# A change to a kernel

A Trainium2 kernel in Tile for eight cores. Each change is traced through the code before it is run; then its result is given, and at the end why.

## The inputs

From the reference program:

~~~python
D_MODEL = 1024
BATCH = 1
SEQ = 256
DEPTH = 2
N_MEM = 256
N_MIXERS = 2
N_CONV_LAYERS = (DEPTH + 1) // 2
N_NSA_LAYERS = DEPTH // 2
CONV_WIDTH = 3
NSA_HEADS = 16
NSA_HEAD_DIM = D_MODEL // NSA_HEADS
NSA_KV_GROUPS = 4
NSA_HPG = NSA_HEADS // NSA_KV_GROUPS
CMP_BLOCK = 32
CMP_STRIDE = 16
CMP_HIDDEN = 2 * NSA_HEAD_DIM
SEL_BLOCK = 64
SEL_TOPK = 16
SEL_FORCE = 1.0e4
WINDOW = 512
Q_BLOCK = 128
XATTN_HEADS = 4
XATTN_HEAD_DIM = 128
XATTN_WIDTH = XATTN_HEADS * XATTN_HEAD_DIM
MIX_WIDTH = D_MODEL + XATTN_WIDTH
CONV_IN_WIDTH = 3 * D_MODEL + XATTN_WIDTH
NSA_IN_WIDTH = (NSA_HEADS * NSA_HEAD_DIM + 6 * NSA_KV_GROUPS * NSA_HEAD_DIM
                + 3 * NSA_HEADS + XATTN_WIDTH)
FFN_HIDDEN = ((8 * D_MODEL + 3 * 256 - 1) // (3 * 256)) * 256
REL_BUCKETS = 32
REL_MAX_DIST = 128
RMS_EPS = 1e-6
NEG = -1e30
kernel_name = "hybrid_shortconv_nsa_interleaved"
_drawn_inputs = setup_float32
def setup_float32(seed: int = 0) -> dict:
    key = jax.random.key(0)
    ks = jax.random.split(key, 24)
    nrm = lambda k, shape, fan_in: jax.random.normal(k, shape, jnp.float32) * (fan_in ** -0.5)
    gain = lambda k, shape: 1.0 + 0.1 * jax.random.normal(k, shape, jnp.float32)
    return {
        "x": jax.random.normal(ks[0], (BATCH, SEQ, D_MODEL), jnp.float32),
        "mem": jax.random.normal(ks[1], (BATCH, N_MEM, D_MODEL), jnp.float32),
        "norm_mix_g": gain(ks[2], (DEPTH, D_MODEL)),
        "norm_mem_g": gain(ks[3], (DEPTH, D_MODEL)),
        "norm_ffn_g": gain(ks[4], (DEPTH, D_MODEL)),
        "norm_final_g": gain(ks[5], (D_MODEL,)),
        "w_in_conv": nrm(ks[6], (N_CONV_LAYERS, D_MODEL, CONV_IN_WIDTH), D_MODEL),
        "conv_w": nrm(ks[7], (N_CONV_LAYERS, CONV_WIDTH, D_MODEL), CONV_WIDTH),
        "w_in_nsa": nrm(ks[8], (N_NSA_LAYERS, D_MODEL, NSA_IN_WIDTH), D_MODEL),
        "cmp_pos_k": 0.1 * jax.random.normal(ks[9], (N_NSA_LAYERS, CMP_BLOCK, NSA_HEAD_DIM), jnp.float32),
        "cmp_w1_k": nrm(ks[10], (N_NSA_LAYERS, CMP_BLOCK * NSA_HEAD_DIM, CMP_HIDDEN), CMP_BLOCK * NSA_HEAD_DIM),
        "cmp_w2_k": nrm(ks[11], (N_NSA_LAYERS, CMP_HIDDEN, NSA_HEAD_DIM), CMP_HIDDEN),
        "cmp_pos_v": 0.1 * jax.random.normal(ks[12], (N_NSA_LAYERS, CMP_BLOCK, NSA_HEAD_DIM), jnp.float32),
        "cmp_w1_v": nrm(ks[13], (N_NSA_LAYERS, CMP_BLOCK * NSA_HEAD_DIM, CMP_HIDDEN), CMP_BLOCK * NSA_HEAD_DIM),
        "cmp_w2_v": nrm(ks[14], (N_NSA_LAYERS, CMP_HIDDEN, NSA_HEAD_DIM), CMP_HIDDEN),
        "rel_bias": 0.5 * jax.random.normal(ks[15], (REL_BUCKETS, NSA_HEADS), jnp.float32),
        "w_mem_kv": nrm(ks[16], (DEPTH, D_MODEL, 2 * XATTN_WIDTH), D_MODEL),
        "w_out": nrm(ks[17], (DEPTH, MIX_WIDTH, D_MODEL), MIX_WIDTH),
        "w_ffn_in": nrm(ks[18], (DEPTH, D_MODEL, 2 * FFN_HIDDEN), D_MODEL),
        "w_ffn_out": nrm(ks[19], (DEPTH, FFN_HIDDEN, D_MODEL), FFN_HIDDEN),
    }
def setup_float32(seed=0):
    import zlib
    import numpy as np
    out = dict(_drawn_inputs(seed))
    spreads = {}
    factors = {'norm_mem_g': 5.544,
     'cmp_pos_k': 64.0,
     'cmp_pos_v': 3.762,
     'cmp_w1_k': 4.014,
     'cmp_w2_k': 3.787,
     'rel_bias': 2.959}
    for name, (base, spread) in spreads.items():
        noise = np.random.default_rng([zlib.crc32(name.encode()), seed]).standard_normal(out[name].shape)
        drawn = base * np.exp(spread * noise) if base else spread * noise
        out[name] = __import__('jax').numpy.asarray(drawn.astype(out[name].dtype))
    for name, factor in factors.items():
        out[name] = (out[name] * factor).astype(out[name].dtype)
    return out
def setup_inputs():
    return {k: jnp.asarray(v).astype(jnp.bfloat16) for k, v in setup_float32(0).items()}
~~~

## The kernel

This version passes the check below.

~~~python
import math
import numpy as np
from concourse import mybir, bass
A = mybir.AluOpType
AF = mybir.ActivationFunctionType
bf = mybir.dt.bfloat16
f32 = mybir.dt.float32
NEG = -1e30
EPS = 1e-6
def input_shard_spec():
    return {}
def _onehots():
    n = np.arange(512)
    nf = np.maximum(n, 1).astype(np.float32)
    large = 16 + (np.log(nf / np.float32(16)) / np.float32(math.log(8)) * np.float32(16)).astype(np.int32)
    bucket = np.where(n < 16, n, np.minimum(large, 31))
    fwd = np.zeros((33, 512), np.float32)
    rev = np.zeros((33, 512), np.float32)
    for i in range(512):
        d = i - 256
        fwd[bucket[d] if d >= 0 else 32, i] = 1.0
        d = 255 - i
        rev[bucket[d] if d >= 0 else 32, i] = 1.0
    return np.concatenate([fwd, rev], axis=1)
class _InOrder:
    def __init__(self, tc, eng):
        self._tc, self._eng = tc, eng
    def __getattr__(self, name):
        f = getattr(self._eng, name)
        if not callable(f):
            return f
        def call(*a, **k):
            r = f(*a, **k)
            if hasattr(r, "ins"):
                self._tc.keep_in_program_order(r)
            return r
        return call
def kernel(tc, ins, outs):
    nc = tc.nc
    out = outs[0]
    G = [list(range(8))]
    import ml_dtypes
    oh_dram = nc.inline_tensor(_onehots().astype(ml_dtypes.bfloat16))
    ud = nc.dram_tensor("u_rep", [2, 128, 512], bf)
    with tc.sbuf_pool(name="sb", bufs=1) as P, tc.sbuf_pool(name="wk", bufs=2) as W2, \
            tc.psum_pool(name="ps", bufs=6) as PS, tc.psum_pool(name="pt", bufs=2) as PT:
        sb = lambda shape, dt, name: P.tile(shape, dt, name=name)
        wk = lambda shape, dt, name: W2.tile(shape, dt, name=name)
        bank = lambda: PS.tile([128, 512], f32, name="p")
        tbank = lambda: PT.tile([128, 8, 128], bf, name="t")
        T, V, S, PL, SP = (_InOrder(tc, e) for e in (nc.tensor, nc.vector, nc.scalar, nc.gpsimd, nc.sync))
        mm = T.matmul
        ex = []
        for l in range(4):
            for hf in range(2):
                rcv = sb([128, 8, 128], bf, f"rcv{l}{hf}")
                hT = sb([128, 8, 128], bf, f"hT{l}{hf}")
                ssr = sb([128, 8, 1], f32, f"ssr{l}{hf}")
                snd = sb([128, 8, 128], bf, f"snd{l}{hf}")
                hb = sb([128, 128], bf, f"hb{l}{hf}")
                ssb = sb([128, 1], f32, f"ssb{l}{hf}")
                ex.append((rcv, hT, ssr, snd, hb, ssb))
        with tc.collective(replica_groups=G, shared_outs=[t[:] for e in ex for t in e[:3]],
                           shared_ins=[t[:] for e in ex for t in e[3:]], sems=24) as cc:
            kp = lambda ap: ap.rearrange("(k p) c -> p k c", p=128)
            def load(name, ap, shape):
                t = sb(shape, bf, name)
                SP.dma_start(out=t[:], in_=ap)
                return t
            x_sb = sb([128, 2, 1024], bf, "x_sb")
            mem_sb = sb([128, 2, 1024], bf, "mem_sb")
            for t, nm in ((mem_sb, "mem"), (x_sb, "x")):
                for hf in range(2):
                    SP.dma_start(out=t[:, hf, :], in_=ins[nm][0, hf * 128:(hf + 1) * 128, :])
            ident = sb([128, 128], bf, "ident")
            PL.memset(ident[:], 1.0)
            PL.affine_select(out=ident[:], in_=ident[:], compare_op=A.is_equal, fill=0.0, base=0,
                             pattern=[[-1, 128]], channel_multiplier=1)
            identf = sb([128, 128], f32, "identf")
            PL.tensor_copy(identf[:], ident[:])
            pid = SP.partition_id()
            pidp = PL.partition_id()
            grows0 = sb([24, 128], bf, "grows0")
            grows = sb([32, 128], bf, "grows")
            grows2 = sb([32, 128], bf, "grows2")
            V.memset(grows[:], 0.0)
            oh = sb([33, 1024], bf, "oh")
            tab = sb([33, 2], bf, "tab")
            V.memset(tab[:], NEG)
            one_ = sb([128, 1], f32, "one_")
            V.memset(one_[:], 1.0)
            S.activation(one_[:], one_[:], AF.Exp)
            grp = pid // 2
            mhalf = sb([128, 4], f32, "mhalf")
            PL.memset(mhalf[:], -0.5)
            PL.memset(mhalf[:, 3:4], -1.0)
            fsc = sb([128, 2], f32, "fsc")
            PL.memset(fsc[:, 0:1], 4.0)
            PL.memset(fsc[:, 1:2], 2.0)
            nsc = sb([128, 3], f32, "nsc")
            PL.memset(nsc[:, 0:1], 1.0)
            PL.memset(nsc[:, 1:2], 4.0)
            PL.memset(nsc[:, 2:3], 128.0)
            ones = sb([128, 1], bf, "ones")
            PL.memset(ones[:], 1.0)
            vp = sb([128, 258], f32, "vp")
            PL.memset(vp[:, 0:2], 0.0)
            S.dma_start(out=grows0[0:8, :], in_=ins["norm_mix_g"][0].rearrange("(k p) -> k p", p=128))
            S.dma_start(out=grows0[8:24, :], in_=ins["norm_mem_g"].rearrange("l (k p) -> (l k) p", p=128))
            def load_wkv(l):
                t = sb([128, 8, 192], bf, f"wkv{l}")
                wm = kp(ins["w_mem_kv"][l])
                SP.dma_start(out=t[:, :, 0:128], in_=wm[:, :, bass.ds(grp * 128, 128)])
                SP.dma_start(out=t[:, :, 128:192], in_=wm[:, :, bass.ds(pid * 64 + 512, 64)])
                return t
            def load_wo(l):
                wt_ = load(f"wot{l}", ins["w_out"][l, bass.ds(pid * 128, 128), :], [128, 1024])
                wm_ = load(f"wom{l}", ins["w_out"][l, bass.ds(pid * 64 + 1024, 64), :], [64, 1024])
                return wt_, wm_
            def load_wi(l, gu):
                wf = kp(ins["w_ffn_in"][l])
                SP.dma_start(out=wfi[l][:, :, gu * 352:gu * 352 + 352], in_=wf[:, :, bass.ds(pid * 352 + 2816 * gu, 352)])
            def load_wfo(l):
                SP.dma_start(out=wfo[l][:, 0:2, :], in_=ins["w_ffn_out"][l, bass.ds(pid * 352, 256), :].rearrange("(k p) c -> p k c", p=128))
                SP.dma_start(out=wfo[l][0:96, 2, :], in_=ins["w_ffn_out"][l, bass.ds(pid * 352 + 256, 96), :])
            wns = kp(ins["w_in_nsa"][0])
            def load_wn_kv(ids):
                for i in ids:
                    dst = {0: 128, 1: 192, 2: 256, 4: 320, 3: 512, 5: 576}[i]
                    SP.dma_start(out=wn[:, :, dst:dst + 64], in_=wns[:, :, bass.ds(grp * 64 + 1024 + i * 256, 64)])
            def load_w1(i):
                nm = "kv"[i]
                SP.dma_start(out=w1[:, i], in_=ins[f"cmp_w1_{nm}"][0].rearrange("(j p) c -> p j c", p=128))
                for a in range(2):
                    SP.dma_start(out=w2[:, i, a, :], in_=ins[f"cmp_w2_{nm}"][0])
            def after(*aps):
                SP.keepalive_nop([SP.lower_ap(ap) for ap in aps])
            wcv = kp(ins["w_in_conv"][0])
            wkv = [load_wkv(0)]
            SP.dma_start(out=grows[24:27, :], in_=ins["conv_w"][0, :, bass.ds(pid * 128, 128)])
            SP.dma_start(out=grows[27:29, :], in_=ins["norm_ffn_g"][:, bass.ds(pid * 128, 128)])
            SP.dma_start(out=grows[29:30, :], in_=ins["norm_mix_g"][1:2, bass.ds(pid * 128, 128)])
            SP.dma_start(out=grows[30:31, :], in_=ins["norm_final_g"][bass.ds(pid * 128, 128)].unsqueeze(0))
            SP.dma_start(out=tab[0:32, :], in_=ins["rel_bias"][:, bass.ds(pid * 2, 2)])
            SP.dma_start(out=oh[:], in_=oh_dram[:])
            wq0 = load("wq0", wcv[:, :, bass.ds(grp * 128 + 3072, 128)], [128, 8, 128])
            wB = sb([128, 3, 8, 128], bf, "wB")
            for i in (0, 1, 2):
                SP.dma_start(out=wB[:, i], in_=wcv[:, :, bass.ds(pid * 128 + i * 1024, 128)])
            wo = [load_wo(0), None]
            xcol = load("xcol", ins["x"][0, :, bass.ds(pid * 128, 128)].rearrange("(k p) c -> p k c", p=128), [128, 2, 128])
            wfi = [sb([128, 8, 704], bf, f"wfi{l}") for l in range(2)]
            wfo = [sb([128, 3, 1024], bf, f"wfo{l}") for l in range(2)]
            wn = sb([128, 8, 646], bf, "wn")
            wgate = sb([128, 8, 48], bf, "wgate")
            wnd = [t[:, i, :].rearrange("p (k c) -> p k c", k=8) for t in (x_sb, mem_sb) for i in range(2)]
            w1 = sb([128, 2, 16, 128], bf, "w1")
            w2 = sb([128, 2, 2, 64], bf, "w2")
            wkv.append(load_wkv(1))
            load_wi(0, 0)
            load_wi(0, 1)
            SP.dma_start(out=grows2[0:16, :], in_=ins["cmp_pos_k"][0].rearrange("(j a) d -> j (a d)", a=2))
            SP.dma_start(out=grows2[16:32, :], in_=ins["cmp_pos_v"][0].rearrange("(j a) d -> j (a d)", a=2))
            def loads_ffn0():
                after(ex[1][3][:])
                load_wfo(0)
                after(ex[0][5][:])
                SP.dma_start(out=wn[:, :, 0:128], in_=wns[:, :, bass.ds(pid * 128, 128)])
            def loads_ffn0b():
                after(ex[1][5][:])
                load_wn_kv((2, 4, 0, 1))
                SP.dma_start(out=wn[:, :, 384:512], in_=wns[:, :, bass.ds(grp * 128 + 2608, 128)])
                load_wn_kv((3, 5))
                SP.dma_start(out=wgate[:], in_=wns[:, :, 2560:2608])
            def loads_nsa():
                after(ex[3][5][:])
                load_w1(0)
                load_w1(1)
                wo[1] = load_wo(1)
                load_wi(1, 0)
                load_wi(1, 1)
                load_wfo(1)
            def sumsq(src, dst, use_act):
                junk = wk([128, 1024], bf, "junk")
                if use_act:
                    S.activation(junk[:], src, AF.Square, accum_out=dst)
                else:
                    V.tensor_tensor_reduce(out=junk[:], in0=src, in1=src, scale=1.0, scalar=0.0,
                                           op0=A.mult, op1=A.add, accum_out=dst)
            def rms2(ss, r):
                V.tensor_scalar(ss[:], ss[:], 1.0 / 1024, EPS, op0=A.mult, op1=A.add)
                PL.tensor_tensor(r[:], ss[:], mhalf[:, 0:2], op=A.pow)
            def warm(n):
                p = bank()
                for _ in range(n):
                    mm(p[:, 0:128], lhsT=ident[:], rhs=ident[:], start=True, stop=True)
            tg = tbank()
            T.transpose(tg[:, 0, 0:24], grows0[:], ident[0:24, 0:24])
            gT = sb([128, 32], f32, "gT")
            gT1 = sb([128, 8], f32, "gT1")
            V.tensor_copy(gT[:, 0:24], tg[:, 0, 0:24])
            posT = sb([128, 32], bf, "posT")
            def gains_late():
                tg = tbank()
                T.transpose(tg[:, 0, 0:32], grows[0:32, :], ident[0:32, 0:32])
                V.tensor_copy(gT1[:], tg[:, 0, 24:32])
            def pos_late():
                tg = tbank()
                T.transpose(tg[:, 0, 0:32], grows2[:], ident[0:32, 0:32])
                S.copy(posT[:], tg[:, 0, 0:32])
            BT = [sb([128, 256], bf, f"BT{h}") for h in range(2)]
            Bc = sb([128, 2, 2, 16], f32, "Bc")
            PL.memset(Bc[:], NEG)
            vmask = sb([128, 1], f32, "vmask")
            PL.memset(vmask[:], 1.0)
            PL.affine_select(out=vmask[:], in_=vmask[:], compare_op=A.is_ge, fill=0.0, base=-31,
                             pattern=[[0, 1]], channel_multiplier=1)
            rm = sb([128, 2], f32, "rm")
            rx = sb([128, 2], f32, "rx")
            ssm = sb([128, 2], f32, "ssm")
            ssx = sb([128, 2], f32, "ssx")
            memT = sb([128, 8, 256], bf, "memT")
            hn0 = sb([128, 8, 256], bf, "hn0")
            for hf in range(2):
                sumsq(mem_sb[:, hf, :], ssm[:, hf:hf + 1], True)
            for hf in range(2):
                sumsq(x_sb[:, hf, :], ssx[:, hf:hf + 1], True)
            for hf in range(2):
                t = tbank()
                for k in range(8):
                    T.transpose(t[:, k, :], mem_sb[:, hf, k * 128:(k + 1) * 128], ident[:])
                V.tensor_copy(memT[:, :, hf * 128:(hf + 1) * 128], t[:])
            rms2(ssm, rm)
            def x_T(hf):
                t = tbank()
                for k in range(8):
                    T.transpose(t[:, k, :], x_sb[:, hf, k * 128:(k + 1) * 128], ident[:])
                return t
            def x_scale(hf, t):
                V.tensor_tensor(hn0[:, :, hf * 128:(hf + 1) * 128], t[:], gT[:, 0:8].unsqueeze(2).to_broadcast([128, 8, 128]), op=A.mult)
            def fold_kv(l, act=0):
                for k in range(8):
                    g = gT[:, 8 + 8 * l + k:9 + 8 * l + k]
                    if l:
                        PL.tensor_scalar(wkv[l][:, k, :], wkv[l][:, k, :], g, None, op0=A.mult)
                    elif k < 8 - act:
                        V.tensor_scalar(wkv[l][:, k, :], wkv[l][:, k, :], g, None, op0=A.mult)
                    else:
                        S.activation(wkv[l][:, k, :], wkv[l][:, k, :], AF.Copy, scale=g)
            def xattn_kv(l):
                kT = sb([128, 2, 256], bf, f"xkT{l}")
                vN = sb([128, 2, 64], bf, f"xvN{l}")
                kn = wk([128, 2, 2, 128], bf, "kn")
                yield kT, vN, kn
                for m in range(2):
                    p = bank()
                    for k in range(8):
                        mm(p[:, 0:192], lhsT=memT[:, k, m * 128:(m + 1) * 128],
                           rhs=wkv[l][:, k, :], start=k == 0, stop=k == 7)
                    S.activation(kn[:, 0, m, :], p[:, 0:128], AF.Copy, scale=rm[:, m:m + 1])
                    S.activation(vN[:, m, :], p[:, 128:192], AF.Copy, scale=rm[:, m:m + 1])
                    V.scalar_tensor_tensor(kn[:, 1, m, :], in0=p[:, 0:128], scalar=rm[:, m:m + 1],
                                           in1=kn[:, 0, m, :], op0=A.mult, op1=A.subtract)
                    yield
            def xattn_kT(kv):
                kT, vN, kn = kv
                t = tbank()
                for i in range(2):
                    for m in range(2):
                        T.transpose(t[:, i * 2 + m, :], kn[:, i, m, :], ident[:])
                V.tensor_copy(kT[:].rearrange("p a b -> p (a b)"), t[:, 0:4, :].rearrange("p a b -> p (a b)"))
            SC = 128 ** -0.5
            def xattn(qT, kv, dst, psc):
                kT, vN, _ = kv
                p = bank()
                mm(p[:, 0:256], lhsT=qT[0], rhs=kT[:, 0, :], start=True, stop=False)
                mm(p[:, 0:256], lhsT=qT[0], rhs=kT[:, 1, :], start=False, stop=False)
                mm(p[:, 0:256], lhsT=qT[1], rhs=kT[:, 0, :], start=False, stop=True)
                m = wk([128, 1], f32, "xm")
                V.reduce_max(m[:], p[:, 0:256], axis=mybir.AxisListType.X)
                V.tensor_scalar(m[:], m[:], psc, -1.0, op0=A.mult, op1=A.mult)
                yield
                pr = wk([128, 256], bf, "xp")
                sm = wk([128, 1], f32, "xsum")
                S.activation(pr[:], p[:, 0:256], AF.Exp, bias=m[:], scale=psc, accum_out=sm[:])
                V.reciprocal(sm[:], sm[:])
                V.tensor_scalar(pr[:], pr[:], sm[:], None, op0=A.mult)
                yield
                t = tbank()
                for i in range(2):
                    T.transpose(t[:, i, :], pr[:, i * 128:(i + 1) * 128], ident[:])
                pT = wk([128, 2, 128], bf, "xpT")
                S.copy(pT[:], t[:, 0:2, :])
                p = bank()
                for i in range(2):
                    mm(p[0:64, 0:128], lhsT=vN[:, i, :], rhs=pT[:, i, :], start=i == 0, stop=i == 1)
                S.copy(dst, p[0:64, 0:128])
            sem_i = [0]
            def bcast(dst, src, **kw):
                sem = cc.sems[sem_i[0]]
                sem_i[0] += 1
                n = cc.remote_dma_broadcast_einops(dst[:], src[:], remote_sem=sem, **kw)
                cc.wait_inc(sem, n, acquire=[dst[:]])
            hres = sb([128, 256], f32, "hres")
            GC = (3, 5, 4, 6)
            def send(l, hf, p0, p1):
                snd = ex[l * 2 + hf][3]
                S.copy(snd[:, 0:4, :].rearrange("p a b -> p (a b)"), p0[:])
                V.tensor_copy(snd[:, 4:8, :].rearrange("p a b -> p (a b)"), p1[:])
                bcast(ex[l * 2 + hf][0], snd, rearrange="R p S f -> S p R f")
            def reduce(l, hf):
                rcv, hT, ssr, snd, hb, ssb = ex[l * 2 + hf]
                p = bank()
                hr = hres[:, hf * 128:(hf + 1) * 128]
                mm(p[:, 0:128], lhsT=identf[:], rhs=hr, start=True, stop=False)
                for j in range(8):
                    mm(p[:, 0:128], lhsT=ident[:], rhs=rcv[:, j, :], start=False, stop=j == 7)
                V.tensor_scalar(hb[:], p[:, 0:128], gT1[:, GC[l]:GC[l] + 1], None, op0=A.mult)
                bcast(hT, hb, repeat="R p f -> S p R f")
                sq = wk([128, 128], bf, "sq")
                S.activation(sq[:], p[:, 0:128], AF.Square)
                if l < 3:
                    V.tensor_copy(hr, p[:, 0:128])
                yield
                p = bank()
                mm(p[:, 0:1], lhsT=sq[:], rhs=ones[:], start=True, stop=True)
                V.tensor_scalar(ssb[:], p[:, 0:1], 1.0 / 1024, EPS / 8, op0=A.mult, op1=A.add)
                bcast(ssr, ssb, repeat="R p f -> S p R f")
                yield
            def rstat(l, hf, sc, ex_col, n):
                u = wk([128, 1], f32, "u")
                V.reduce_sum(u[:], ex[l * 2 + hf][2][:].rearrange("p a b -> p (a b)"), axis=mybir.AxisListType.X)
                r = wk([128, 3], f32, "r3")
                if sc is None:
                    PL.tensor_tensor(r[:, 0:1], u[:], mhalf[:, 0:1], op=A.pow)
                else:
                    u3 = wk([128, 3], f32, "u3")
                    V.tensor_scalar(u3[:, 0:n], sc, u[:], None, op0=A.mult)
                    PL.tensor_tensor(r[:, 0:n], u3[:, 0:n], mhalf[:, ex_col:ex_col + n], op=A.pow)
                return r
            def mix_out(l, hf, tok, mo, wo):
                ps = [bank(), bank()]
                for s_, w, first in ((mo, wo[1], True), (tok, wo[0], False)):
                    for j in range(8):
                        mm(ps[j // 4][:, (j % 4) * 128:(j % 4 + 1) * 128], lhsT=w[:, j * 128:(j + 1) * 128],
                           rhs=s_, start=first and j % 4 == 0, stop=not first and j % 4 == 3)
                send(l, hf, ps[0], ps[1])
            apad = [sb([128, 384], bf, f"apad{i}") for i in range(2)]
            for a_ in apad:
                PL.memset(a_[:, 352:384], 0.0)
            def ffn(l, hf, lay):
                wi, wo = wfi[lay], wfo[lay]
                hT = ex[(l - 1) * 2 + hf][1]
                pg, pu = bank(), bank()
                for k in range(8):
                    mm(pg[:, 0:352], lhsT=hT[:, k, :], rhs=wi[:, k, 0:352], start=k == 0, stop=k == 7)
                rh = rstat(l - 1, hf, fsc[:], 2, 2)
                yield
                for k in range(8):
                    mm(pu[:, 0:352], lhsT=hT[:, k, :], rhs=wi[:, k, 352:704], start=k == 0, stop=k == 7)
                th = wk([128, 352], f32, "th")
                S.activation(th[:], pg[:, 0:352], AF.Tanh, scale=rh[:, 0:1])
                V.scalar_tensor_tensor(th[:], in0=th[:], scalar=1.0, in1=pg[:, 0:352], op0=A.add, op1=A.mult)
                a = apad[hf]
                V.scalar_tensor_tensor(a[:, 0:352], in0=th[:], scalar=rh[:, 1:2], in1=pu[:, 0:352], op0=A.mult, op1=A.mult)
                yield
                t = tbank()
                for i in range(3):
                    T.transpose(t[:, i, :], a[:, i * 128:i * 128 + 128], ident[:])
                aT = wk([128, 3, 128], bf, "aT")
                V.tensor_copy(aT[:], t[:, 0:3, :])
                yield
                ps = [bank(), bank()]
                for j in range(8):
                    for i, n in ((0, 128), (1, 128), (2, 96)):
                        mm(ps[j // 4][:, (j % 4) * 128:(j % 4 + 1) * 128], lhsT=wo[0:n, i, j * 128:(j + 1) * 128],
                           rhs=aT[0:n, i, :], start=i == 0, stop=i == 2)
                send(l, hf, ps[0], ps[1])
                yield
                yield from reduce(l, hf)
            tokT = sb([128, 256], bf, "tokT")
            qT0 = sb([128, 2, 256], bf, "qT0")
            moT = [sb([64, 256], bf, f"moT{l}") for l in range(2)]
            cw = gT1[:, 0:3]
            kvs = [None, None]
            def bias_tables():
                for h in range(2):
                    p = bank()
                    mm(p[:], lhsT=tab[:, h:h + 1].to_broadcast([33, 128]), rhs=oh[:, 512:1024], start=True, stop=True)
                    u = wk([128, 512], bf, "urep")
                    S.mul(u[:], p[:], 8.0)
                    SP.dma_start(out=ud[h], in_=u[:])
                p = bank()
                for hf in range(2):
                    for c in range(7 if hf == 0 else 15):
                        o = 256 + hf * 128 - (16 * c + 31)
                        mm(p[:, hf * 32 + c * 2:hf * 32 + c * 2 + 2], lhsT=oh[:, o:o + 128], rhs=tab[:], start=True, stop=True)
                for hf in range(2):
                    n = 7 if hf == 0 else 15
                    S.copy(Bc[:, hf, :, 0:n], p[:, hf * 32:hf * 32 + 2 * n].rearrange("p (c h) -> p h c", h=2))
            def bias_back():
                for h in range(2):
                    src = ud[h].rearrange("a b -> (a b)")[127:127 + 128 * 511].rearrange("(a b) -> a b", b=511)[:, 0:256]
                    SP.dma_start(out=BT[h][:], in_=src)
            psc = sb([128, 2], f32, "psc")
            R1 = sb([128, 256], f32, "R1")
            R2 = sb([128, 256], f32, "R2")
            t0, t1 = x_T(0), x_T(1)
            x_scale(0, t0)
            fold_kv(0, 4)
            x_scale(1, t1)
            rms2(ssx, rx)
            V.tensor_scalar(psc[:], rx[:], SC, None, op0=A.mult)
            kv_ = xattn_kv(0)
            kvs[0] = next(kv_)
            for _ in kv_:
                pass
            fold_kv(1)
            def chan_proj(w):
                p = bank()
                for k in range(8):
                    mm(p[:, 0:256], lhsT=w[:, k, :], rhs=hn0[:, k, :], start=k == 0, stop=k == 7)
                return p[:, 0:256]
            p = chan_proj(wq0)
            S.copy(qT0[:, 0, :], p)
            V.tensor_tensor(qT0[:, 1, :], p, qT0[:, 0, :], op=A.subtract)
            xattn_kT(kvs[0])
            gains_late()
            p = bank()
            for hf in range(2):
                mm(p[:, hf * 128:(hf + 1) * 128], lhsT=rx[:, hf:hf + 1].to_broadcast([128, 128]), rhs=identf[:], start=True, stop=True)
            S.copy(R1[:], p[:, 0:256])
            S.activation(R2[:], p[:, 0:256], AF.Square)
            xa = [xattn((qT0[:, 0, hf * 128:hf * 128 + 128], qT0[:, 1, hf * 128:hf * 128 + 128]), kvs[0],
                        moT[0][:, hf * 128:hf * 128 + 128], psc[:, hf:hf + 1]) for hf in range(2)]
            cS = sb([128, 256], f32, "cS")
            bS = sb([128, 256], f32, "bS")
            cv = sb([128, 256], f32, "cv")
            next(xa[0])
            next(xa[1])
            p = chan_proj(wB[:, 0])
            V.tensor_tensor(bS[:], p, R1[:], op=A.mult)
            next(xa[0])
            next(xa[1])
            p = chan_proj(wB[:, 1])
            V.tensor_tensor(cS[:], p, R2[:], op=A.mult)
            p = chan_proj(wB[:, 2])
            for x_ in xa:
                for _ in x_:
                    pass
            V.tensor_tensor(vp[:, 2:258], p, cS[:], op=A.mult)
            V.tensor_scalar(cv[:], vp[:, 0:256], cw[:, 0:1], None, op0=A.mult)
            V.scalar_tensor_tensor(cv[:], in0=vp[:, 1:257], scalar=cw[:, 1:2], in1=cv[:], op0=A.mult, op1=A.add)
            V.scalar_tensor_tensor(cv[:], in0=vp[:, 2:258], scalar=cw[:, 2:3], in1=cv[:], op0=A.mult, op1=A.add)
            V.tensor_tensor(tokT[:], bS[:], cv[:], op=A.mult)
            bias_tables()
            bias_back()
            t = tbank()
            for hf in range(2):
                T.transpose(t[:, hf, :], xcol[:, hf, :], ident[:])
            S.copy(hres[:], t[:, 0:2, :].rearrange("p a b -> p (a b)"))
            hcon = sb([128, 5], f32, "hcon")
            hconB = sb([128, 2, 8], f32, "hconB")
            def pos_const():
                p = bank()
                for i in range(2):
                    for j in range(16):
                        mm(p[:, i:i + 1], lhsT=w1[:, i, j, :], rhs=posT[:, i * 16 + j:i * 16 + j + 1], start=j == 0, stop=j == 15)
                V.tensor_copy(hconB[:], p[:, 0:2].unsqueeze(2).to_broadcast([128, 2, 8]))
                ht = wk([128, 1], f32, "ht")
                S.activation(ht[:], hconB[:, 0, 0:1], AF.Tanh, scale=0.5)
                V.scalar_tensor_tensor(hcon[:, 4:5], in0=ht[:], scalar=1.0, in1=hconB[:, 0, 0:1], op0=A.add, op1=A.mult)
            QK = sb([128, 5, 256], bf, "QK")
            kvD = sb([128, 2, 258], bf, "kvD")
            vN = sb([128, 2, 128], bf, "vN")
            PL.memset(kvD[:, :, 0:1], 0.0)
            PL.memset(kvD[:, :, 256:258], 0.0)
            hmk = sb([128, 16], bf, "hmk")
            PL.memset(hmk[:], 0.0)
            hmv = sb([128, 2, 32], bf, "hmv")
            PL.memset(hmv[:], 0.0)
            Vc = [sb([64, 128], bf, f"Vc{i}") for i in range(2)]
            Pc = [sb([128, 2, 32], bf, f"Pc{i}") for i in range(2)]
            for i in range(2):
                PL.memset(Vc[i][:], 0.0)
                PL.memset(Pc[i][:], 0.0)
            tok1 = sb([128, 256], bf, "tok1")
            def nsa(hf):
                sl = slice(hf * 128, (hf + 1) * 128)
                c0 = 1 + hf * 128
                hT = ex[2 + hf][1]
                def chan(p, i, w):
                    for k in range(8):
                        mm(p[:, i * 128:(i + 1) * 128], lhsT=w(k), rhs=hT[:, k, :], start=k == 0, stop=k == 7)
                twice = lambda o: lambda k: wnd[o // 64][:, k, :]
                r = rstat(1, hf, nsc[:], 0, 3)
                yield
                pq, pR = bank(), bank()
                R = wk([128, 128], f32, "Rn")
                def rows():
                    mm(pR[:, 0:128], lhsT=r[:, 0:1].to_broadcast([128, 128]), rhs=identf[:], start=True, stop=True)
                    S.copy(R[:], pR[:, 0:128])
                if hf:
                    rows()
                chan(pq, 0, twice(0))
                chan(pq, 1, twice(64))
                chan(pq, 2, lambda k: wn[:, k, 256:384])
                if not hf:
                    rows()
                V.tensor_tensor(QK[:, 0:3, sl], pq[:, 0:384].rearrange("p (a b) -> p a b", a=3),
                                R[:].unsqueeze(1).to_broadcast([128, 3, 128]), op=A.mult)
                yield
                pk = bank()
                chan(pk, 0, twice(128))
                chan(pk, 1, twice(192))
                for a in range(2):
                    V.tensor_tensor(kvD[a * 64:a * 64 + 64, :, c0 - a:c0 - a + 128],
                                    pk[a * 64:a * 64 + 64, 0:256].rearrange("p (a b) -> p a b", a=2),
                                    R[a * 64:a * 64 + 64].unsqueeze(1).to_broadcast([64, 2, 128]), op=A.mult)
                yield
                p1, px = bank(), bank()
                for k in range(8):
                    mm(p1[:, 0:134], lhsT=hT[:, k, :], rhs=wn[:, k, 512:646], start=k == 0, stop=k == 7)
                chan(px, 0, lambda k: wn[:, k, 384:512])
                gth = wk([128, 6], f32, "gth")
                S.activation(vN[:, hf, :], p1[:, 0:128], AF.Copy, scale=r[:, 0:1])
                S.activation(gth[:], p1[:, 128:134], AF.Tanh, scale=r[:, 1:2])
                S.copy(QK[:, 3, sl], px[:, 0:128])
                V.tensor_tensor(QK[:, 4, sl], px[:, 0:128], QK[:, 3, sl], op=A.subtract)
                PL.tensor_scalar(gth[:], gth[:], 0.5, 0.5, op0=A.mult, op1=A.add)
                if hf == 0:
                    PL.tensor_scalar(gth[:, 0:2], gth[:, 0:2], vmask[:], None, op0=A.mult)
                yield
                b0 = 0 if hf == 0 else 7
                nk = 128 * (hf + 1)
                pS = [bank(), bank()]
                for b in range(2):
                    for h in range(2):
                        hp = slice(b * 64, b * 64 + 64)
                        mm(pS[b][:, h * 256:h * 256 + nk], lhsT=QK[hp, h, sl], rhs=QK[hp, 2, 0:nk], start=True, stop=True)
                mx = wk([128, 6], f32, "mx")
                sm = wk([128, 6], f32, "sm")
                L = wk([128, 2, 2, 256], f32, "L")
                Lc = wk([128, 2, 16], f32, "Lc")
                Pr = wk([128, 2, 2, 256], bf, "Pr")
                Pcx = wk([128, 2, 16], f32, "Pcx")
                for b in range(2):
                    for h in range(2):
                        ci = 2 + b * 2 + h
                        V.tensor_tensor_reduce(out=L[:, h, b, 0:nk], in0=pS[b][:, h * 256:h * 256 + nk], in1=BT[h][:, 256 - nk:256],
                                               scale=1.0, scalar=-3e38, op0=A.add, op1=A.max, accum_out=mx[:, ci:ci + 1])
                    V.tensor_scalar(mx[:, 2 + 2 * b:4 + 2 * b], mx[:, 2 + 2 * b:4 + 2 * b], -0.125, None, op0=A.mult)
                yield
                xa = xattn((QK[:, 3, sl], QK[:, 4, sl]), kvs[1], moT[1][:, sl], r[:, 2:3])
                next(xa)
                yield
                for b in range(2):
                    for h in range(2):
                        ci = 2 + b * 2 + h
                        S.activation(Pr[:, h, b, 0:nk], L[:, h, b, 0:nk], AF.Exp, bias=mx[:, ci:ci + 1], scale=0.125, accum_out=sm[:, ci:ci + 1])
                    yield
                next(xa)
                yield
                for _ in xa:
                    pass
                yield
                p = bank()
                for i in range(2):
                    for j in range(16):
                        st = 1 + 16 * b0 + 2 * j
                        nb = 8 if hf else 7
                        mm(p[:, i * 8:i * 8 + nb], lhsT=w1[:, i, j, :],
                           rhs=kvD[:, i, st:st + 16 * (nb - 1) + 1:16], start=i == 0 and j == 0, stop=False)
                p3 = p[:, 0:16].rearrange("p (a b) -> p a b", a=2)[:, :, 0:nb]
                mm(p3, lhsT=identf[:], rhs=hconB[:, :, 0:nb], start=False, stop=True)
                hth = wk([128, 2, 8], f32, "hth")
                S.activation(hth[:, :, 0:nb], p3, AF.Tanh, scale=0.5)
                hx = wk([128, 2, 8], f32, "hx")
                V.scalar_tensor_tensor(hx[:, :, 0:nb], in0=hth[:, :, 0:nb], scalar=1.0, in1=p3, op0=A.add, op1=A.mult)
                V.tensor_scalar(hmk[:, b0:b0 + nb], hx[:, 0, 0:nb], hcon[:, 4:5], None, op0=A.subtract)
                V.tensor_copy(hmv[:, :, b0:b0 + nb], hx[:, 1, 0:nb].unsqueeze(1).to_broadcast([128, 2, nb]))
                yield
                p = bank()
                mm(p[:, 0:16], lhsT=w2[:, 0].rearrange("p a b -> p (a b)"), rhs=hmk[:], start=True, stop=True)
                mm(p[0:64, 128:256], lhsT=hmv[:].rearrange("p a b -> p (a b)"), rhs=w2[:, 1].rearrange("p a b -> p (a b)"), start=True, stop=True)
                kc2 = wk([128, 16], bf, "kc2")
                S.mul(kc2[:], p[:, 0:16], 1.0 / 32)
                S.mul(Vc[hf][0:16, 0:64], p[0:16, 128:192], 0.5)
                S.mul(Vc[hf][32:48, 64:128], p[32:48, 192:256], 0.5)
                yield
                p = bank()
                for h in range(2):
                    mm(p[:, h * 16:h * 16 + 16], lhsT=QK[:, h, sl], rhs=kc2[:], start=True, stop=True)
                for h in range(2):
                    V.tensor_tensor_reduce(out=Lc[:, h, :], in0=p[:, h * 16:h * 16 + 16], in1=Bc[:, hf, h, :],
                                           scale=1.0, scalar=-3e38, op0=A.add, op1=A.max, accum_out=mx[:, h:h + 1])
                V.tensor_scalar(mx[:, 0:2], mx[:, 0:2], -1.0, None, op0=A.mult)
                for h in range(2):
                    S.activation(Pcx[:, h, :], Lc[:, h, :], AF.Exp, bias=mx[:, h:h + 1], scale=1.0, accum_out=sm[:, h:h + 1])
                yield
                V.reciprocal(sm[:], sm[:])
                V.tensor_tensor(sm[:], sm[:], gth[:], op=A.mult)
                for h in range(2):
                    for b in range(2):
                        ci = 2 + b * 2 + h
                        V.tensor_scalar(Pr[:, h, b, 0:nk], Pr[:, h, b, 0:nk], sm[:, ci:ci + 1], None, op0=A.mult)
                for h in range(2):
                    PL.tensor_scalar(Pc[hf][:, h, 0:16], Pcx[:, h, :], sm[:, h:h + 1], None, op0=A.mult)
                yield
                nb2 = hf + 1
                PrT = wk([128, 8, 128], bf, "PrT")
                tP = tbank()
                for h in range(2):
                    for b in range(2):
                        for i in range(nb2):
                            T.transpose(tP[:, (h * 2 + b) * nb2 + i, :], Pr[:, h, b, i * 128:(i + 1) * 128], ident[:])
                V.tensor_copy(PrT[:, 0:4 * nb2, :], tP[:, 0:4 * nb2, :])
                tC = tbank()
                T.transpose(tC[0:64, 0, :], Pc[hf][:].rearrange("p a b -> p (a b)"), ident[:])
                PcT = wk([64, 128], bf, "PcT")
                S.copy(PcT[:], tC[0:64, 0, :])
                yield
                pO = bank()
                mm(pO[:, 0:128], lhsT=Vc[hf][:], rhs=PcT[:], start=True, stop=False)
                for h in range(2):
                    for b in range(2):
                        for i in range(nb2):
                            mm(pO[h * 64:h * 64 + 64, 0:128], lhsT=vN[:, i, b * 64:b * 64 + 64], rhs=PrT[:, (h * 2 + b) * nb2 + i, :],
                               start=False, stop=b == 1 and i == nb2 - 1)
                V.tensor_copy(tok1[:, sl], pO[:, 0:128])
                yield
                mix_out(2, hf, tok1[:, sl], moT[1][:, sl], wo[1])
                yield
                yield from reduce(2, hf)
            def final(hf):
                r = rstat(3, hf, None, 0, 1)
                hT = ex[6 + hf][1]
                t = tbank()
                for k in range(8):
                    T.transpose(t[:, k, :], hT[:, k, :], ident[:])
                o = wk([128, 1024], bf, "junk")
                tf = t[:].rearrange("p a b -> p (a b)")
                V.tensor_scalar(o[:, 0:512], tf[:, 0:512], r[:, 0:1], None, op0=A.mult)
                S.activation(o[:, 512:1024], tf[:, 512:1024], AF.Copy, scale=r[:, 0:1])
                SP.dma_start(out=out[0, hf * 128:(hf + 1) * 128, :], in_=o[:])
            def half(hf):
                sl = slice(hf * 128, (hf + 1) * 128)
                mix_out(0, hf, tokT[:, sl], moT[0][:, sl], wo[0])
                yield
                yield from reduce(0, hf)
                yield from ffn(1, hf, 0)
                yield from nsa(hf)
                yield from ffn(3, hf, 1)
                final(hf)
                yield
            gens = [half(0), half(1)]
            def run(s):
                for ch in s:
                    if ch.isdigit():
                        warm(int(ch))
                        continue
                    next(gens[0 if ch == "A" else 1], 0)
            run("AB")
            kvs[1] = next(kv_ := xattn_kv(1))
            next(kv_)
            run("A")
            pos_late()
            run("A" "3B")
            loads_ffn0()
            run("ABABA")
            loads_ffn0b()
            for i in range(4):
                PL.tensor_copy(wnd[i].rearrange("p k (a c) -> p k a c", a=2),
                               wn[:, :, i * 64:i * 64 + 64].unsqueeze(2).to_broadcast([128, 8, 2, 64]))
            run("BABB" "3AA")
            next(kv_)
            run("B")
            xattn_kT(kvs[1])
            PL.tensor_copy(wn[:, :, 640:646].rearrange("p k (b h) -> p k b h", h=2),
                           wgate[:].rearrange("p k (b h) -> p k b h", h=16)[:, :, :, bass.ds(pidp * 2, 2)])
            run("A" "BB")
            loads_nsa()
            run("AAAAA" "B" "AA" "B" "A" "BB" "A" "BB")
            pos_const()
            run("A" "B" "AA" "BBB" "A" "BB" "A" "B" "A" "B" "A" "BB" "5" "AA" "6B")
            run("ABABABABB" "5" "AA" "6BB")
            run("AB")
~~~

## The check

Each version is built for the chip and then run in the instruction-level simulator with its race detector on. The run must end, and the outputs must be finite and agree with the reference within bounds. A version can fail by a data race, a semaphore race, a deadlock, NaN or inf, wrong values, a read of memory that it has not written, or a refusal by the build. The simulator fills memory that was never written with NaN and refuses most reads of bytes that still belong to an earlier tile. Tile gives a tile its slot at its first write; tiles of one tag take their slots in the order in which the code first writes them, while other ready work may be reordered; a deadlock over slots is found when the kernel is built.

## Change 1, to the kernel above

~~~diff
--- before.py
+++ after.py
@@ -120,9 +120,11 @@
             def load_wi(l, gu):
                 wf = kp(ins["w_ffn_in"][l])
                 SP.dma_start(out=wfi[l][:, :, gu * 352:gu * 352 + 352], in_=wf[:, :, bass.ds(pid * 352 + 2816 * gu, 352)])
-            def load_wfo(l):
-                SP.dma_start(out=wfo[l][:, 0:2, :], in_=ins["w_ffn_out"][l, bass.ds(pid * 352, 256), :].rearrange("(k p) c -> p k c", p=128))
-                SP.dma_start(out=wfo[l][0:96, 2, :], in_=ins["w_ffn_out"][l, bass.ds(pid * 352 + 256, 96), :])
+            def load_wfo(l, parts=(0, 1)):
+                if 0 in parts:
+                    SP.dma_start(out=wfo[l][:, 0:2, :], in_=ins["w_ffn_out"][l, bass.ds(pid * 352, 256), :].rearrange("(k p) c -> p k c", p=128))
+                if 1 in parts:
+                    SP.dma_start(out=wfo[l][0:96, 2, :], in_=ins["w_ffn_out"][l, bass.ds(pid * 352 + 256, 96), :])
             wns = kp(ins["w_in_nsa"][0])
             def load_wn_kv(ids):
                 for i in ids:
@@ -161,17 +163,23 @@
             load_wi(0, 1)
             SP.dma_start(out=grows2[0:16, :], in_=ins["cmp_pos_k"][0].rearrange("(j a) d -> j (a d)", a=2))
             SP.dma_start(out=grows2[16:32, :], in_=ins["cmp_pos_v"][0].rearrange("(j a) d -> j (a d)", a=2))
-            def loads_ffn0():
-                after(ex[1][3][:])
-                load_wfo(0)
-                after(ex[0][5][:])
-                SP.dma_start(out=wn[:, :, 0:128], in_=wns[:, :, bass.ds(pid * 128, 128)])
-            def loads_ffn0b():
-                after(ex[1][5][:])
-                load_wn_kv((2, 4, 0, 1))
-                SP.dma_start(out=wn[:, :, 384:512], in_=wns[:, :, bass.ds(grp * 128 + 2608, 128)])
-                load_wn_kv((3, 5))
-                SP.dma_start(out=wgate[:], in_=wns[:, :, 2560:2608])
+            def loads_ffn0(i):
+                if i == 0:
+                    after(ex[0][3][:])
+                    load_wfo(0, (1,))
+                    after(ex[1][3][:])
+                    load_wn_kv((2,))
+                elif i == 1:
+                    after(ex[0][5][:])
+                    load_wn_kv((4, 0))
+                else:
+                    after(ex[1][5][:])
+                    load_wfo(0, (0,))
+                    SP.dma_start(out=wn[:, :, 0:128], in_=wns[:, :, bass.ds(pid * 128, 128)])
+                    load_wn_kv((1,))
+                    SP.dma_start(out=wn[:, :, 384:512], in_=wns[:, :, bass.ds(grp * 128 + 2608, 128)])
+                    load_wn_kv((3, 5))
+                    SP.dma_start(out=wgate[:], in_=wns[:, :, 2560:2608])
             def loads_nsa():
                 after(ex[3][5][:])
                 load_w1(0)
@@ -283,6 +291,7 @@
                 pr = wk([128, 256], bf, "xp")
                 sm = wk([128, 1], f32, "xsum")
                 S.activation(pr[:], p[:, 0:256], AF.Exp, bias=m[:], scale=psc, accum_out=sm[:])
+                yield
                 V.reciprocal(sm[:], sm[:])
                 V.tensor_scalar(pr[:], pr[:], sm[:], None, op0=A.mult)
                 yield
@@ -440,8 +449,9 @@
             next(xa[1])
             p = chan_proj(wB[:, 0])
             V.tensor_tensor(bS[:], p, R1[:], op=A.mult)
-            next(xa[0])
-            next(xa[1])
+            for _ in range(2):
+                next(xa[0])
+                next(xa[1])
             p = chan_proj(wB[:, 1])
             V.tensor_tensor(cS[:], p, R2[:], op=A.mult)
             p = chan_proj(wB[:, 2])
@@ -551,18 +561,17 @@
                                                scale=1.0, scalar=-3e38, op0=A.add, op1=A.max, accum_out=mx[:, ci:ci + 1])
                     V.tensor_scalar(mx[:, 2 + 2 * b:4 + 2 * b], mx[:, 2 + 2 * b:4 + 2 * b], -0.125, None, op0=A.mult)
                 yield
-                xa = xattn((QK[:, 3, sl], QK[:, 4, sl]), kvs[1], moT[1][:, sl], r[:, 2:3])
-                next(xa)
-                yield
                 for b in range(2):
                     for h in range(2):
                         ci = 2 + b * 2 + h
                         S.activation(Pr[:, h, b, 0:nk], L[:, h, b, 0:nk], AF.Exp, bias=mx[:, ci:ci + 1], scale=0.125, accum_out=sm[:, ci:ci + 1])
                     yield
+                xa = xattn((QK[:, 3, sl], QK[:, 4, sl]), kvs[1], moT[1][:, sl], r[:, 2:3])
                 next(xa)
                 yield
-                for _ in xa:
-                    pass
+                next(xa)
+                yield
+                next(xa)
                 yield
                 p = bank()
                 for i in range(2):
@@ -579,6 +588,9 @@
                 V.scalar_tensor_tensor(hx[:, :, 0:nb], in0=hth[:, :, 0:nb], scalar=1.0, in1=p3, op0=A.add, op1=A.mult)
                 V.tensor_scalar(hmk[:, b0:b0 + nb], hx[:, 0, 0:nb], hcon[:, 4:5], None, op0=A.subtract)
                 V.tensor_copy(hmv[:, :, b0:b0 + nb], hx[:, 1, 0:nb].unsqueeze(1).to_broadcast([128, 2, nb]))
+                yield
+                for _ in xa:
+                    pass
                 yield
                 p = bank()
                 mm(p[:, 0:16], lhsT=w2[:, 0].rearrange("p a b -> p (a b)"), rhs=hmk[:], start=True, stop=True)
@@ -661,27 +673,29 @@
                         continue
                     next(gens[0 if ch == "A" else 1], 0)
             run("AB")
-            kvs[1] = next(kv_ := xattn_kv(1))
-            next(kv_)
+            loads_ffn0(0)
+            run("4A")
+            pos_late()
             run("A")
-            pos_late()
-            run("A" "3B")
-            loads_ffn0()
+            loads_ffn0(1)
+            run("4B")
             run("ABABA")
-            loads_ffn0b()
-            for i in range(4):
+            loads_ffn0(2)
+            for i in (2, 0, 1, 3):
                 PL.tensor_copy(wnd[i].rearrange("p k (a c) -> p k a c", a=2),
                                wn[:, :, i * 64:i * 64 + 64].unsqueeze(2).to_broadcast([128, 8, 2, 64]))
             run("BABB" "3AA")
+            kvs[1] = next(kv_ := xattn_kv(1))
             next(kv_)
             run("B")
+            next(kv_)
             xattn_kT(kvs[1])
             PL.tensor_copy(wn[:, :, 640:646].rearrange("p k (b h) -> p k b h", h=2),
                            wgate[:].rearrange("p k (b h) -> p k b h", h=16)[:, :, :, bass.ds(pidp * 2, 2)])
             run("A" "BB")
             loads_nsa()
-            run("AAAAA" "B" "AA" "B" "A" "BB" "A" "BB")
+            run("AAAAAAA" "B" "A" "B" "A" "BBB")
             pos_const()
-            run("A" "B" "AA" "BBB" "A" "BB" "A" "B" "A" "B" "A" "BB" "5" "AA" "6B")
+            run("A" "B" "A" "B" "A" "B" "AA" "BBBB" "A" "B" "A" "B" "A" "BBB" "5" "AA" "6B")
             run("ABABABABB" "5" "AA" "6BB")
             run("AB")
~~~

### Trace

**Step 1. The hunks.**
- `load_wfo(l, parts=(0, 1))` can load `wfo[l][:, 0:2]` and `wfo[l][0:96, 2]` separately.
- `loads_ffn0(i)` replaces two functions. It has three stages that write `wfo[0]`, `wn` and `wgate`, each behind `after` on `ex[..][3]` or `ex[..][5]`.
- `xattn` gains a yield between the Exp and the reciprocal. It touches tags "xm", "xp" and "xsum" and one bank "p".
- The conv part drives `xa[0]` and `xa[1]` twice more through `range(2)`.
- `nsa` moves the first `next(xa)` behind the Pr exponentials, adds a third `next`, and finishes `xa` after the compression.
- The driver moves `xattn_kv(1)`, changes warm counts, reorders the `wnd` copies and changes the run strings.

**Step 2. Split loads: is every byte still written before its read?**
Stage 0 writes `wfo[0][0:96, 2]` and `wn` columns 256:320 (id 2). Stage 1 writes 320:384 (id 4) and 128:192 (id 0). Stage 2 writes `wfo[0][:, 0:2]`, `wn` 0:128, 192:256 (id 1), 384:512, 512:640 (ids 3 and 5) and `wgate`. Together they cover 0:640, and 640:646 comes from the `wgate` copy, so nothing is missing. Rows 96:128 of `wfo[0][:, 2]` stay unwritten, but the reader uses `(2, 96)` and `wo[0:n, i, ...]`. Layer 1 calls `load_wfo(1)` with both parts by default.

**Step 3. Numbering a half.**
Step 1 is `mix_out`; 2 and 3 are the two parts of `reduce`; 4 to 7 are ffn, with the send in 7; 8 and 9 are `reduce`; 10 is `rstat` in nsa; 11 is pq; 12 is pk; 13 is p1 and px; 14 is pS.
The new version goes on with 15 and 16 (Pr exponentials), 17 (xa max), 18 (xa Exp), 19 (xa normalise), 20 (compression), 21 (xa end), 22 (kc2), 23 (Lc), 24 (sums), 25 (transposes), 26 (pO), 27 (`mix_out`), 28 and 29 (`reduce`), 30 to 33 (ffn), 34 and 35 (`reduce`), 36 (`final`). That is one step more than before.

**Step 4. Do the run strings reach 36?**
- A1 B1, stage 0, warm, A2, `pos_late`, A3, stage 1, warm, B2.
- A4 B3 A5 B4 A6, stage 2, `wnd` copies, then B5 A7 B6 B7, warm, A8 A9.
- kv part m=0, B8, kv part m=1, `xattn_kT`, gate copy, A10 B9 B10, `loads_nsa`.
- A11 to A17, B11, A18, B12, A19, B13 to B15, `pos_const`.
- A20 B16 A21 B17 A22 B18 A23 A24 B19 to B22 A25 B23 A26 B24 A27 B25 to B27, warm, A28 A29, warm, B28.
- A30 B29 A31 B30 A32 B31 A33 B32 B33, warm, A34 A35, warm, B34 B35. Then A36 B36.

Both halves run `final` in the last `run("AB")`, so both output rows are stored.

**Step 5. Generator counts.**
`xattn` now yields after the max, after the Exp and after the normalisation. Conv calls one `next` and then two, and drains in `for x_ in xa`. nsa calls `next` in 17, 18 and 19 and drains in 21. None of these runs out early, so no StopIteration arises inside `nsa`. `moT[1][:, sl]` is written in step 21 and read by `mix_out` in step 27.

**Step 6. Does each `after` name bytes already written in program order?**
`ex[0][3]` and `ex[1][3]` are written by `send` in A1 and B1, before stage 0. `ex[0][5]` (ssb) is written in A3, before stage 1. `ex[1][5]` is written in B3, before stage 2. `loads_nsa` waits on `ex[3][5]`, written in B9. So every wait has an earlier producer. Could SP block a producer behind itself? For each of these waits, the weights and `xcol` that its producer needs were issued by SP before it. `bias_back` also precedes them. No cycle appears.

**Step 7. Consumers of the late loads.**
The first read of `wfo[0]` is A7, after stage 2. `wn[:, :, 256:384]` is read from A11, after all stages. The `wnd` copies read `wn` 0:256 after stage 2. The order `(2, 0, 1, 3)` keeps each source and destination pair `wnd[i]` and `i * 64`, so only the sequence changes. They overwrite `x_sb` and `mem_sb`, whose last readers are the squares and transposes before the driver; Tile orders that overwrite. `wgate` is loaded in stage 2 before the 640:646 copy, and A13 reads the result.

**Step 8. Is `kvs[1]` ready?**
`kvs[1] = next(kv_ := xattn_kv(1))` now stands after A9. The two following `next(kv_)` write `kn` and `vN` for m=0 and m=1, and `xattn_kT` then fills `kT`. The first use is A17, whose arguments are evaluated there. `memT`, `rm` and the folded `wkv[1]` are untouched between. The "kn" tag has two slots and two tiles.

**Step 9. Bank slots: can a held "p" starve T?**
There are six slots, and the engine wrappers keep program order, so a hold that is released before six newer banks are first written starves nothing. The A17 bank is held until the Exp in A18; between lie pq and pR of B11, two banks. The B17 bank is held over A22, one bank. ffn's pg from A4 to A5 sees one bank from B3 and then pu; from A30 to A31 it sees B29's one and then pu. In conv, two xattn banks are held over `chan_proj(wB[:, 0])`, and the first round of the new loop releases them with both Exps. Warm takes one bank with no reader. The six slots suffice, with no cycle.

**Step 10. Work tags with two slots.**
"xp" and "xsum" live from 18 to 21 and 18 to 19; conv's two tiles are finished, and A and B take one slot each. "r3" is written at A4, B4, A10, B10, A30, B30 and so on. A10's tile is last read as psc in A18, before A30, and B10's in B18, before B30. "Rn" ends in step 12, "gth", "mx" and "sm" in 24, "Pr" in 25, with one tile per half. "xm" ends at the Exp. The added yield keeps only `sm` and `pr` alive, so nothing is overrun.

**Step 11. Shared state of the halves.**
`hmk` columns 0:7 come from A20, the rest from B20. A22 reads `hmk[:]` and `hmv` before B20 in program order. Unfilled columns are zeros from the memset, and `Bc` gives them NEG. Could `pos_const` come too late? It runs before A20, which reads `hconB` and `hcon`, and after `loads_nsa` and `pos_late`. For `kvD`, A20 reads columns up to 1 + 30 + 96 = 127; B12 writes from 128, so its earlier position does no harm. B14 reads `QK` 0:256 after A11 wrote the first half.

**Step 12. Exchanges.**
The bcast order is A1, B1, A2, A3, B2, B3 and onward, 4 × 2 × 3 = 24 in total for `sems=24`. Every core runs the same list, and each `ex` buffer is used once. Does the PL queue block a remote send, if sends are issued there? The `wnd` copies wait at the latest on stage 2, which waits on B3, already earlier on every queue. Which engine carries the sends is not printed, but the program-order argument holds for any.

**Step 13. Forecast.**
No fault is found. No new tile or operand form appears, so the legality of instructions and the space are unchanged. The riskiest new access is the read of `wfo[0][:, 0:2]` in A7, whose load moved behind `after(ex[1][5][:])`. It is closed by `loads_ffn0(2)` standing before `run("BABB" "3AA")`. The held xattn bank is closed by the Exp in step 18. The version should pass.

Verdict before the run: it passes the check (chance of passing: 94 in 100).

### Result

The version passed the check.

## Why change 1 passed

A near version read memory that it had not written, or went out of bounds:

~~~text
concourse.bass_interp.WorkerFailure: Worker process crashed during simulation: 1 (exit code 1), 2 (exit code 1), 3 (exit code 1), 4 (exit code 1), 5 (exit code 1), 6 (exit code 1), 7 (exit code 1), 8 (exit code 1)
Worker 1 raised RuntimeError: Attempt to read data for sbuf tensor hconB_508 (id: 128) accessed memory that's uninitialized
(The other workers' errors are in this exception's `raised`, and on stderr.)
~~~

From that version to this one:

~~~diff
--- before.py
+++ after.py
@@ -566,5 +566,6 @@
                         ci = 2 + b * 2 + h
                         S.activation(Pr[:, h, b, 0:nk], L[:, h, b, 0:nk], AF.Exp, bias=mx[:, ci:ci + 1], scale=0.125, accum_out=sm[:, ci:ci + 1])
-                    xa = xattn((QK[:, 3, sl], QK[:, 4, sl]), kvs[1], moT[1][:, sl], r[:, 2:3])
+                    yield
+                xa = xattn((QK[:, 3, sl], QK[:, 4, sl]), kvs[1], moT[1][:, sl], r[:, 2:3])
                 next(xa)
                 yield
~~~

A place that breaks if a half loses a single step is the read of `hconB` in the compression step of `nsa`. `hconB` is written only by `pos_const()`, and read as `mm(p3, lhsT=identf[:], rhs=hconB[:, :, 0:nb], start=False, stop=True)`. Order follows the run strings: a generator step count decides whether the reader is issued after its writer.

In this version step 14 of a half is the pS step. The `yield` inside `for b in range(2):` makes steps 15 and 16, and the three `next(xa)` are 17 to 19. Compression is therefore step 20. `run("AAAAAAA" "B" "A" "B" "A" "BBB")` takes A through 19; then comes `pos_const()`, and the next string's first "A" is step 20. The margin is one step.

The near version lacks that `yield` and makes `xa` inside the loop. Both Pr passes and the first `next(xa)` fall into step 15, so compression is step 18, and A18 is issued before `pos_const()`. That matches its message, "sbuf tensor hconB_508 ... accessed memory that's uninitialized". The deciding rule comes from the message and the stated check: bytes that a plain matmul reads must be written before the read. Tile cannot order a read behind a write that the code issues later. Exchange order and bank holds also stand as counted.

On a chip. No chip run of this version is shown, and a pass in the simulator leaves that open.

The trace in hindsight. The forecast was right. Step 11 decided it, "It runs before A20", on the step 4 count that puts A19 before `pos_const`. Step 10 is false in listing "mx" as ending "in 24": its last read is the bias in step 23. Step 11 is false in "the rest from B20": B20 writes `hmk` columns 7:15, and column 15 keeps the memset zero. Step 1 is incomplete where it lists "xm", "xp", "xsum" and one bank "p": `xattn` also writes "xpT", a "t" tile and a second bank "p". Step 13 named `wfo[0]` in A7 as riskiest; the near version's run shows that the compression fails when it comes two steps earlier, and the one-step margin follows from the count. Step 12 left open which engine carries the sends; the pass settles only that the simulator found no cycle.

To carry over. When yields are added to or removed from a generator driven by fixed run strings, recount which step reads each buffer written by a plain call between those strings, here `pos_const()` and `hconB`.
